# A change to a kernel

A Trainium2 kernel in Tile. Each change is traced through the code before it is run; then its result is given, and at the end why.

## The inputs

From the reference program:

~~~python
D_MODEL = 1024
BATCH = 1
SEQ = 2048
DEPTH = 1
D_MIX = D_MODEL
GDN_HEADS = 4
GDN_DK = 128
GDN_DV = 128
GDN_CHUNK = 64
CONV_K = 4
A_LOG_MIN = 1.0
A_LOG_MAX = 8.0
DIFF_HEADS = 4
DIFF_D = 64
ROPE_THETA = 10000.0
Q_BLOCK = 128
LAMBDA_STD = 0.1
EPS = 1e-6
SUBLN_EPS = 1e-5
GDN_QK = GDN_HEADS * GDN_DK
GDN_V = GDN_HEADS * GDN_DV
DIFF_QK = DIFF_HEADS * 2 * DIFF_D
DIFF_V = DIFF_HEADS * 2 * DIFF_D
SPLIT_SIZES = (GDN_QK, GDN_QK, GDN_V, GDN_V, GDN_HEADS, GDN_HEADS,
               DIFF_QK, DIFF_QK, DIFF_V, DIFF_V)
D_IN_PROJ = sum(SPLIT_SIZES)
CONV_CH = 2 * GDN_QK + GDN_V
kernel_name = "hybrid_gdn_diffattn_parallel_heads"
_drawn_inputs = setup_inputs
def setup_inputs(seed: int = 0) -> dict:
    key = jax.random.key(seed)
    ks = jax.random.split(key, 16)
    nrm = lambda k, shape, std: jax.random.normal(k, shape, jnp.float32) * std
    return {
        "x": jax.random.normal(ks[0], (BATCH, SEQ, D_MODEL), jnp.float32),
        "w_norm": 1.0 + nrm(ks[1], (DEPTH, D_MODEL), 0.02),
        "w_in": nrm(ks[2], (DEPTH, D_MODEL, D_IN_PROJ), D_MODEL ** -0.5),
        "conv_w": nrm(ks[3], (DEPTH, CONV_K, CONV_CH), CONV_K ** -0.5),
        "a_log": jnp.log(jax.random.uniform(ks[4], (DEPTH, GDN_HEADS), jnp.float32, A_LOG_MIN, A_LOG_MAX)),
        "dt_bias": nrm(ks[5], (DEPTH, GDN_HEADS), 0.1),
        "gdn_norm_w": 1.0 + nrm(ks[6], (DEPTH, GDN_DV), 0.02),
        "q_norm_w": 1.0 + nrm(ks[7], (DEPTH, DIFF_D), 0.02),
        "k_norm_w": 1.0 + nrm(ks[8], (DEPTH, DIFF_D), 0.02),
        "lambda_q1": nrm(ks[9], (DEPTH, DIFF_D), LAMBDA_STD),
        "lambda_k1": nrm(ks[10], (DEPTH, DIFF_D), LAMBDA_STD),
        "lambda_q2": nrm(ks[11], (DEPTH, DIFF_D), LAMBDA_STD),
        "lambda_k2": nrm(ks[12], (DEPTH, DIFF_D), LAMBDA_STD),
        "subln_w": 1.0 + nrm(ks[13], (DEPTH, 2 * DIFF_D), 0.02),
        "w_out": nrm(ks[14], (DEPTH, D_MIX, D_MODEL), D_MIX ** -0.5),
    }
def setup_inputs(seed=0):
    import zlib
    import numpy as np
    out = dict(_drawn_inputs(seed))
    spreads = {}
    factors = {'w_norm': 2.973,
     'dt_bias': 8.0,
     'gdn_norm_w': 27.946,
     'q_norm_w': 8.0,
     'k_norm_w': 8.0,
     'lambda_q1': 28.092,
     'lambda_k1': 42.113,
     'lambda_k2': 26.976,
     'subln_w': 34.266,
     'lambda_q2': 8.0}
    for name, (base, spread) in spreads.items():
        noise = np.random.default_rng([zlib.crc32(name.encode()), seed]).standard_normal(out[name].shape)
        drawn = base * np.exp(spread * noise) if base else spread * noise
        out[name] = __import__('jax').numpy.asarray(drawn.astype(out[name].dtype))
    for name, factor in factors.items():
        out[name] = (out[name] * factor).astype(out[name].dtype)
    return out
~~~

## The kernel

This version passes the check below. Parts that the changes do not touch are left out, as marked.

~~~python
import math
from contextlib import ExitStack
import concourse.bass as bass
import concourse.tile as tile
from concourse import mybir
from concourse._compat import with_exitstack
F32 = mybir.dt.float32
F32R = mybir.dt.float32r
BF16 = mybir.dt.bfloat16
AF = mybir.ActivationFunctionType
ALU = mybir.AluOpType
AX = mybir.AxisListType
PSUM = bass.MemoryType.PSUM
DRAM = bass.MemoryType.DRAM
P = 128
S = 2048
D = 1024
KT = D // P
H = 4
EPS = 1e-6
SUBLN_EPS = 1e-5
FLT_MAX = 3.4028234e38
LAM_INIT = 0.8 - 0.6 * math.exp(-0.3 * 0)
COL_QA, COL_KA, COL_VA, COL_ZA, COL_BA = 0, 512, 1024, 1536, 2048
COL_QB, COL_KB, COL_VB, COL_ZB = 2056, 2568, 3080, 3592
HALF = 1024
TB = 512
NC = S // P
class Flow:
    class Engine:
        def __init__(self, flow, engine, name):
            self.flow, self.engine, self.name = flow, engine, name
# ... lines 33 to 77 left out
        self.end, self.t, self.last = 0.0, 0.0, None
# ... lines 79 to 82 left out
    def signal(a, b):
        if a is None:
            return 0
        if a == b:
            return {"DVE": 130, "ACT": 150, "POOL": 100}.get(a, 0)
        return 280 if b == "PE" else 200 if a == "PE" else 80 if a == "POOL" else 160
    def after(self, b):
        return self.end + self.signal(self.last, b)
    def op(self, engine, ns, reads=()):
        if engine != self.last:
            self.t = self.after(engine)
            self.last = engine
        elif self.wrote in reads:
            self.t = max(self.t, self.after(engine))
        s = max(self.free[engine], self.t)
        if self.lock:
            for a, b in self.locks["POOL" if engine == "DVE" else "DVE"]:
                if a <= s < b:
                    s = b
            self.locks[engine] = self.locks[engine][-7:] + [(s, s + ns)]
        self.free[engine] = s + ns
        self.busy[engine] += ns
        self.end = max(self.end, s + ns)
    def mm(self, out, lhsT, rhs, **kw):
        n = math.prod(rhs.shape[1:])
        rows, parts = {F32: (2, 2)}.get(lhsT.dtype, (1, 1))
        share = 0.5 if lhsT.dtype == F32R and lhsT.shape[0] == 64 else 1
        mode = tuple(128 if d > 64 else 64 if d > 32 else 32 for d in (lhsT.shape[0], lhsT.shape[-1]))
        if mode != self.mode:
            self.op("PE", 93)
            self.mode = mode
        ns = rows * n / 2.4 + (4 if parts > 1 else 11 if n < 512 else 16)
        self.passes(parts, max(ns * share, 52), (lhsT.shape[-1] / 1.2 + 2) * share)
        return self.nc.tensor.matmul(out=out, lhsT=lhsT, rhs=rhs, **kw)
    def passes(self, parts, ns, load):
        self.op("PE", max(0, load - self.under) + (parts - 1) * max(ns, load) + ns)
        self.under = ns
    def tr(self, out, in_, identity):
        if self.mode != (128, 128):
            self.op("PE", 93)
            self.mode = (128, 128)
        self.passes(1, 110, 109)
        return self.nc.tensor.transpose(out=out, in_=in_, identity=identity)
    def dma(self, out, in_, run=1024, by="SP", **kw):
        if by == "SP":
            if len(self.dmas) > 7:
                self.free["SP"] = max(self.free["SP"], self.dmas[-8])
            self.op("SP", 475)
        else:
            self.op(by, 60)
            self.end += 415
        s = max(self.free["DMA"], self.end + 650)
        self.free["DMA"] = s + 4 * math.prod(out.shape) / 250 * (2 if run < 512 else 1)
        (self.nc.sync if by == "SP" else self.nc.scalar).dma_start(out=out, in_=in_, **kw)
        if by == "SP":
            self.dmas.append(self.free["DMA"] + 1200)
        return self.free["DMA"] + 1200
    def ring(self, name, n, t=0.0):
        self.rings[name] = [t] * n
    def release(self, name):
        self.rings[name].append(self.after("PE"))
    def pick(self, **cost):
        return min(cost, key=lambda e: max(self.free[e], self.after(e)) + cost[e])
    def on(self, name):
        return {"ACT": self.scalar, "DVE": self.vector, "POOL": self.gpsimd}[name]
    def add(self, gen, priority):
        self.streams.append([priority, 0.0, gen, "PE", None, None])
    def step(self, s, start):
        self.end, self.t, self.last, self.wrote = start, start, None, None
        self.stream = s
        ring, held = s[5], False
        if ring is not None:
            held = ring[0] == "+"
            ring = ring.lstrip("+")
            q = self.rings[ring]
            q.remove(min(q))
        for y in s[2]:
            engine, wait, cond, s[5] = y if len(y) == 4 else (*y, None)
            s[3], s[4] = engine, cond
            if wait is None:
                wait = self.signal(self.last, engine)
            s[1] = wait if callable(wait) else max(start, self.end + wait)
            break
        else:
            self.streams.remove(s)
        if ring is not None and not held:
            self.release(ring)
    def run(self):
        for s in list(self.streams):
            self.step(s, 0.0)
        while self.streams:
            best = None
            for s in self.streams:
                if s[4] is not None and not s[4]():
                    continue
                start = s[1]() if callable(s[1]) else s[1]
                if s[3] == "PE":
                    start += self.slack
                start = max(start, self.free[s[3]])
                if s[5] is not None:
                    q = self.rings.get(s[5].lstrip("+"))
                    if not q:
                        continue
                    start = max(start, min(q))
                key = (round(start / 100), s[0])
                if best is None or key < best[0]:
                    best = (key, s, start)
            assert best is not None, "no piece can go on"
            self.step(best[1], best[2])
@with_exitstack
def hybrid_kernel(ctx: ExitStack, tc: tile.TileContext, x, w_norm, w_in, conv_w, a_log, dt_bias,
# ... lines 194 to 200 left out
    const = ctx.enter_context(tc.tile_pool(name="const", bufs=1))
    dram = ctx.enter_context(tc.tile_pool(name="dram", bufs=1, space=DRAM))
    def r(ap):
        return ap.bitcast(F32R)
    def f(ap):
        return ap.bitcast(F32)
    gdx = [dram.tile([4, P, H, 4, P], F32, name=f"gdx{i}") for i in range(4)]
    l_s = [dram.tile([8, P, H, 192], F32, name=f"l_s{i}") for i in range(2)]
    d_s = [dram.tile([P, 2, 1024], F32, name=f"d_s{i}") for i in range(2)]
    qk_s = [[dram.tile([P, 2, S], F32, name=f"qk{i}_{h}") for h in range(H)] for i in range(2)]
    v_s = [[dram.tile([S, 2 * P], F32, name=f"v{i}_{j}") for j in range(2)] for i in range(2)]
    za_s = dram.tile([S, 512], F32, name="za_s")
    zb_s = [dram.tile([P, S], F32, name=f"zb_s{h}") for h in range(H)]
    o_s = dram.tile([P, 2 * H, S], F32, name="o_s")
    part = dram.tile([S, D], F32, name="part")
    hx_s = [[dram.tile([P, KT, TB], F32, name=f"hx{i}_{j}") for j in range(2)] for i in range(2)]
    fl = Flow(nc)
    mm, tr, dma = fl.mm, fl.tr, fl.dma
    act, dve, pool = fl.scalar, fl.vector, fl.gpsimd
    PE, AC, DV, PO, SP = (("PE", None, None), ("ACT", None, None), ("DVE", None, None), ("POOL", None, None),
                          ("SP", None, None))
    NOW = -5000
    ident = const.tile([P, P], F32, name="ident")
    mhalf = const.tile([P, 1], F32, name="mhalf")
    nc.vector.memset(mhalf, -0.5)
    phalf = const.tile([P, 1], F32, name="phalf")
    nc.vector.memset(phalf, 0.5)
    hist = const.tile([P, 12, 3], F32, name="hist")
    nc.vector.memset(hist, 0.0)
    le_blk = const.tile([P, P + 4], F32, name="le_blk")
    le, blk = le_blk[:, :P], le_blk[:, P:]
    gt = const.tile([P, P], F32R, name="gt")
    cw = const.tile([P, 4, 12], F32, name="cw")
    gnw = const.tile([P, P], F32, name="gnw")
    sub = const.tile([P, 1], F32, name="sub")
    dtb = const.tile([P, H], F32, name="dtb")
    alog = const.tile([P, H], F32, name="alog")
    lams = const.tile([P, 2], F32, name="lams")
    wqk = const.tile([P, 2, 64], F32, name="wqk")
    wng = const.tile([P, 2, 64], F32, name="wng")
    ab = const.tile([P, NC, 8], F32, name="ab")
    lsc = const.tile([P, 2], F32, name="lsc")
    lrec = [const.tile([P, 2, 2], F32, name=f"lrec{i}") for i in range(2)]
    eps_s = const.tile([P, 1], F32, name="eps_s")
    thr = const.tile([P, 1], F32, name="thr")
    names = ("beta", "nbeta", "eg", "neg_eg", "egr", "egl", "ghi", "glo", "sv", "iv")
    stat = [{n: const.tile([P, H, 8], F32, name=f"{n}{i}") for n in names} for i in range(2)]
    tmp = [const.tile([P, H, 8], F32, name=f"tmp{i}") for i in range(3)]
    le_ = const.tile([P, 2], F32, name="le_")
    negl = const.tile([P, 1], F32, name="negl")
    sg = const.tile([P, 1], F32, name="sg")
    ea = const.tile([P, H], F32, name="ea")
    c_done = [0]
    T_C = 9000
    pl, pr_ = ExitStack(), ExitStack()
    def tp_(stack, name, side, bufs=1, **kw):
        return stack.enter_context(tc.tile_pool(name=name, bufs=bufs, side=side, reuse_waits="tile", **kw))
    wk = tp_(pl, "wk", "left")
    wp = tp_(pl, "wp", "left", 2)
    hn = tp_(pl, "hn", "left", 2)
    ps_i = tp_(pl, "ps_i", "left", 3, space=PSUM)
    ps_x = tp_(pl, "ps_x", "left", 2, space=PSUM)
    ga = tp_(pr_, "ga", "right")
    ps_g = tp_(pr_, "ps_g", "right", 3, space=PSUM)
    for name, n in (("I", 3), ("X", 2), ("G", 3)):
        fl.ring(name, n)
    def bcast(src):
        return src[0:1, :].to_broadcast([P, src.shape[1]])
    def consts():
        yield "SP", T_C, None
        dma(out=gnw, in_=bcast(gdn_norm_w))
        c_done[0] = 1
        t0 = ga.tile([P, 1024], F32, name="fsX", tag="fsX")
# ... lines 274 to 278 left out
        todo += [(lamv[:, i], bcast(w)) for i, w in enumerate((lambda_q1, lambda_k1, lambda_q2, lambda_k2))]
        todo += [(wqk[:, 0], bcast(q_norm_w)), (wqk[:, 1], bcast(k_norm_w))]
        yield "PE", (lambda: t_c), None, "G"
        tp = ps_g.tile([P, P], F32, name="psg")
        tr(out=tp[:, :48], in_=ct[:48], identity=ident[:48, :48])
        yield DV
        dve.tensor_copy(out=cw.rearrange("p i c -> p (i c)"), in_=tp[:, :48])
        c_done[0] = 2
        for o, i in todo:
            yield "SP", NOW, lambda: n_xl[0] >= XC
            t_c = dma(out=o, in_=i)
        yield SP
        fl.op("SP", 475)
        nc.sync.dma_start(out=sub, in_=subln_w[0].rearrange("(p o) -> p o", o=1), allow_slow_non_contiguous=True)
        yield "DVE", (lambda: t_c + 2000), None
        dve.tensor_copy(out=gt, in_=gt_)
        dve.tensor_scalar(out=sub, in0=sub, scalar1=1.0 - LAM_INIT, scalar2=None, op0=ALU.mult)
        for i in range(2):
            dve.tensor_tensor(out=lamp[:, i], in0=lamv[:, 2 * i], in1=lamv[:, 2 * i + 1], op=ALU.mult)
# ... lines 298 to 301 left out
    GA, GD_, GQ, GV, GZ = range(5)
# ... lines 303 to 307 left out
    passes = [(0, g_za[::-1] + g_gd), (1, g_za[::-1] + g_gd + g_at + g_zb), (0, g_at + g_zb)]
    groups = [(ip, half, kind, arg) for ip, (half, gs) in enumerate(passes) for kind, arg in gs]
    def cols(kind, arg):
        if kind == GA:
            return [(COL_ZA + 256 * arg, 256)] + ([(COL_BA, 8)] if arg == 0 else [])
        if kind == GD_:
            return [((COL_QA, COL_KA, COL_VA)[c] + h * P, P) for c, h in arg]
        if kind == GQ:
            return [(COL_QB + arg * P, P), (COL_KB + arg * P, P)]
        return [((COL_VB if kind == GV else COL_ZB) + 256 * arg, 256)]
    NW, NX5, NXB, NTI, NLR = 264, 3, 2, 5, 4
    W = {}
    w_done = [0]
    HX = {}
    x_ready = [{} for _ in range(6)]
    x_used = [0] * 6
    t_wr, t_wd = [0.0, 0.0], [0.0] * len(groups)
    def w_stream():
        for gi, (ip, half, kind, arg) in enumerate(groups):
            rng = cols(kind, arg)
            n = sum(c for _, c in rng)
            if gi == 1:
                fl.stream[0] = 2
            wrs = []
            for kh in range(2):
                yield "SP", (lambda: t_wr[kh]), lambda: n_xl[0] >= (1 + kh, XW)[gi] if gi < 2 else True
                wr = wk.tile([P, 4, NW], F32, name="wr", bufs=2)
                o = 0
                for c0, c in rng:
                    t = dma(out=wr[:, :, o:o + c],
                            in_=w_in[kh * 512:(kh + 1) * 512, c0:c0 + c].rearrange("(k p) c -> p k c", p=P))
                    o += c
                wrs.append((wr, t))
            wh = wl = None
            for kh in range(2):
                wr, t = wrs[kh]
                k4 = slice(kh * 4, kh * 4 + 4)
                yield "SP", NOW, lambda: w_done[0] > gi - 2
                t = max(t, t_wd[gi - 2] if gi > 1 else 0)
                e = min(("ACT", 96 + 3.3 * n), ("DVE", 69 + 2.1 * n), key=lambda a: max(fl.free[a[0]], t) + a[1])[0]
                yield e, (lambda: t), None
                if kh == 0:
                    wh = wp.tile([P, KT, NW], F32R, name="wh")
                    wl = wp.tile([P, KT, NW], F32R, name="wl")
                if e == "ACT":
                    act.activation(wh[:, k4, :n], wr[:, :, :n], AF.Copy)
                else:
                    dve.tensor_copy(out=wh[:, k4, :n], in_=wr[:, :, :n])
                e = WL[gi * 2 + kh] if gi < 2 else fl.pick(DVE=4.2 * n, POOL=8.5 * n)
                yield e, None, None
                fl.on(e).tensor_tensor(out=wl[:, k4, :n], in0=wr[:, :, :n], in1=f(wh[:, k4, :n]), op=ALU.subtract)
                t_wr[kh] = fl.after("SP")
                W[gi] = (wh, wl, *W.get(gi, ())[2:], fl.after("PE"))
    t_xu = [0.0] * 6
    XW = 8
    XC = 8
    WL = ("DVE", "DVE", "DVE", "DVE")
    PX = (2, 0)
    live5, t_5, t_wn, n_xl = [0], [0.0], [], [0]
    wnb = []
    xq, x_buf = {}, [(0.0, "wk")] * NXB
    def x_load():
        for n in range(16):
            def best():
                b = x_buf + ([(t_5[0], "ga")] if live5[0] < NX5 else [])
                return min(b) if b else None
            yield "SP", (lambda: best()[0]), best
            bf = best()
            if bf[1] == "wk":
                x_buf.remove(bf)
                xt = wk.tile([P, D], F32, name="xt", bufs=NXB)
            else:
                live5[0] += 1
                xt = ga.tile([P, D], F32, name="x5", bufs=NX5)
            n_xl[0] += 1
            t_x = []
            for hs in ([slice(0, TB), slice(TB, D)] if n == 0 else [slice(0, D)]):
                t_x.append(dma(out=xt[:, hs], in_=x[n * P:(n + 1) * P, hs]))
            xq[n] = (xt, t_x[0], bf[1])
            if n == 0:
                for i in range(2):
                    wnb.append(wk.tile([P, TB], F32, name="wnb", tag=f"t1_{i}"))
                    t_wn.append(dma(out=wnb[i], in_=bcast(w_norm)[:, i * TB:(i + 1) * TB]))
                dma(out=ident, in_=c_ident)
    xs = {}
    def warm():
        z = ga.tile([P, TB], BF16, name="fsT", tag="fsT")
        nc.gpsimd.memset(z, 0.0)
        ps = ps_g.tile([P, TB], F32, name="psg")
        for _ in range(N_WARM):
            nc.tensor.matmul(out=ps, lhsT=z[:, :P], rhs=z, start=True, stop=True)
    N_WARM = 14
    def x_scale(par, of):
        for n in range(par, 16, of):
            early = n < 8
            yield "ACT", (lambda: xq[n][1]), (lambda: n in xq and n_xs[0] == n), "G" if early else "X"
            n_xs[0] += 1
            xt, t_x, kind = xq.pop(n)
            junk = ps_g.tile([P, TB], F32, name="psg") if early else ps_x.tile([P, TB], F32, name="tp")
            ssq = wk.tile([P, 2], F32, name=f"ssqx{par}")
            for i in range(2):
                if i and n == 0:
                    yield "ACT", (lambda: t_x + 4 * P * TB / 360), None
                act.activation(junk, xt[:, i * TB:(i + 1) * TB], AF.Square, scale=D ** -0.5,
                               accum_out=ssq[:, i:i + 1])
            yield PO
            rs = wk.tile([P, 1], F32, name=f"rsx{par}")
            pool.tensor_scalar(out=rs, in0=ssq[:, 0:1], scalar1=ssq[:, 1:2], scalar2=EPS, op0=ALU.add, op1=ALU.add)
            pool.tensor_tensor(out=rs, in0=rs, in1=mhalf, op=ALU.pow)
            t_r, t_s = fl.after("DVE"), []
            for i in range(2):
                yield "DVE", (lambda: max(t_r, t_wn[i])), None
                hs = slice(i * TB, (i + 1) * TB)
                dve.scalar_tensor_tensor(out=xt[:, hs], in0=xt[:, hs], scalar=rs, in1=wnb[i], op0=ALU.mult,
                                         op1=ALU.mult)
                t_s.append(fl.after("PE"))
                xs[n] = (xt, t_s, kind)
    n_xs, n_xt = [0], [0]
    def x_split(par, of):
        for n in range(par, 32, of):
            inst, t, kh = n // 8, n // 2 % 4, n % 2
            yield ("PE", (lambda: max(xs[n // 2][1][n % 2], t_xu[inst - 2] if inst > 1 else 0, t_hx[inst - 2] if inst > 1 else 0)),
                   (lambda: n // 2 in xs and len(xs[n // 2][1]) > n % 2 and n_xt[0] == n and (inst < 2 or x_used[inst - 2])), "+X")
            n_xt[0] += 1
            xt, _, kind = xs[n // 2]
            if inst not in HX:
                HX[inst] = (hn.tile([P, KT, TB], F32R, name="hh"), hn.tile([P, KT, TB], F32R, name="hl"))
            hh, hl = HX[inst]
            tp = ps_x.tile([P, 4, P], F32, name="tp")
            for k in range(4):
                tr(out=tp[:, k], in_=xt[:, (kh * 4 + k) * P:(kh * 4 + k + 1) * P], identity=ident)
            if kh and kind == "wk":
                x_buf.append((fl.after("SP"), kind))
            elif kh:
                live5[0] -= 1
                t_5[0] = max(t_5[0], fl.end)
            tk = (slice(None), slice(kh * 4, kh * 4 + 4), slice(t * P, (t + 1) * P))
            yield AC
            act.activation(hh[tk], tp, AF.Copy)
            yield DV
            dve.tensor_tensor(out=hl[tk], in0=tp, in1=f(hh[tk]), op=ALU.subtract)
            fl.release("X")
            x_ready[inst][t] = max(x_ready[inst].get(t, 0), fl.after("PE"))
            if kh:
                xs.pop(n // 2)
                x_done.add((inst, t))
    x_done = set()
    def hx_store():
        for i in range(2):
            yield "SP", (lambda: max(x_ready[i].values())), lambda: all((i, t) in x_done for t in range(4))
            for kh in range(2):
                for j in range(2):
                    yield "SP", NOW, lambda: w_done[0] >= HXW + 3 * (4 * i + 2 * kh + j) // 4
                    t_hx[i] = dma(out=hx_s[i][j][:, kh * 4:kh * 4 + 4], in_=f(HX[i][j][:, kh * 4:kh * 4 + 4]))
    t_hx = [0.0] * 2
    HXW = 2
    x_late = [0.0] * 6
    def hx_load():
        for i in range(2):
            yield "SP", (lambda: max(t_xu[i + 2], t_hx[i])), lambda: x_used[i + 2]
            hx = (hn.tile([P, KT, TB], F32, name="hh"), hn.tile([P, KT, TB], F32, name="hl"))
            HX[i + 4] = tuple(r(h[:, :, :]) for h in hx)
            for kh in range(2):
                for j in range(2):
                    yield "SP", NOW, None
                    t = dma(out=hx[j][:, kh * 4:kh * 4 + 4], in_=hx_s[i][j][:, kh * 4:kh * 4 + 4])
                if kh == 0:
                    x_ready[i + 4] = {n: t for n in range(4)}
                x_late[i + 4] = t
            x_done.update((i + 4, n) for n in range(4))
    epi = []
    def in_jobs():
        jobs = []
        for gi, (ip, half, kind, arg) in enumerate(groups):
            for tb in range(2):
                if kind == GA and (arg == 0 or gi == 0):
                    js = [[t] for t in range(4)]
                elif kind in (GA, GQ, GV):
                    js = [[2 * t, 2 * t + 1] for t in range(2)]
                else:
                    js = [c for c in range(2)]
                jobs += [(gi, tb, what) for what in js]
        last = [gi for gi in range(len(groups) - 1) if groups[gi + 1][0] != groups[gi][0]] if SWAP else []
        return sorted(jobs, key=lambda a: (a[0], 0) if a[0] not in last and a[0] + 1 not in last else
                      (a[0] + (a[0] + 1 in last) - 1, a[1]))
    SWAP = True
    def in_proj():
        KS = 2
        jobs = in_jobs()
        g_end = {gi: n for n, (gi, _, _) in enumerate(jobs)}
        x_end = {groups[gi][0] * 2 + tb: n for n, (gi, tb, _) in enumerate(jobs)}
        for ji, (gi, tb, what) in enumerate(jobs):
            ip, half, kind, arg = groups[gi]
            inst = ip * 2 + tb
            tok_major = isinstance(what, list)
            need = what if tok_major else range(4)
            yield ("PE", (lambda: max(W[gi][2], *(x_ready[inst][t] for t in need))),
                   (lambda: gi in W and all((inst, t) in x_done for t in need)), "+I")
            ps = ps_i.tile([P, 512], F32, name="psi")
            wh, wl = W[gi][:2]
            hh, hl = HX[inst]
            n = NW if kind == GA and arg == 0 else 256
            first = True
            for it, t in enumerate(what if tok_major else [what]):
                for k0 in range(0, KT, KS):
                    if not first:
                        if k0 == KT // 2:
                            yield "PE", (lambda: max(x_late[inst], W[gi][3])), lambda: len(W[gi]) == 4
                        else:
                            yield "PE", NOW, None
                    first = False
                    for k in range(k0, k0 + KS):
                        st, sp = k == 0, k == KT - 1
                        if tok_major:
                            o = ps[:, it * 256:it * 256 + n]
                            ts_ = slice(t * P, (t + 1) * P)
                            mm(out=o, lhsT=hh[:, k, ts_], rhs=wh[:, k, :n], start=st, stop=False)
                            mm(out=o, lhsT=hh[:, k, ts_], rhs=wl[:, k, :n], start=False, stop=False)
                            mm(out=o, lhsT=hl[:, k, ts_], rhs=wh[:, k, :n], start=False, stop=sp)
                        else:
                            cs_ = slice(t * P, (t + 1) * P)
                            mm(out=ps, lhsT=wh[:, k, cs_], rhs=hh[:, k], start=st, stop=False)
                            mm(out=ps, lhsT=wh[:, k, cs_], rhs=hl[:, k], start=False, stop=False)
                            mm(out=ps, lhsT=wl[:, k, cs_], rhs=hh[:, k], start=False, stop=sp)
            epi.append((ps, ip, half, tb, kind, arg, what, fl.end))
            if x_end[inst] == ji:
                x_used[inst] = 1
                t_xu[inst] = fl.end
            if g_end[gi] == ji:
                w_done[0] = gi + 1
                t_wd[gi] = fl.after("ACT")
    n_epi = [0]
    n_conv, t_conv = [[0] * H for _ in range(3)], [[0.0] * H for _ in range(3)]
# ... lines 541 to 545 left out
    NJ = len(in_jobs())
    def epilogue(par, of):
        t_f = 0.0
        for n in range(par, NJ, of):
            yield "ACT", -5000, lambda: len(epi) > n
            ps, ip, half, tb, kind, arg, what, t_end = epi[n]
            epi[n] = None
            t0 = half * 8 + tb * 4
            ts_ = slice(t0 * P, (t0 + 4) * P)
            raw = lambda shape, dt=F32: wk.tile(shape, dt, name=f"raw{par}")
            acc = lambda shape, dt=F32: wk.tile(shape, dt, name=f"acc{par}")
            yield "ACT", (lambda: max(t_end + 200, t_f)), lambda: (c_done[0] > (kind == GD_) + 2 * (kind in (GQ, GZ))
                                                                     and (kind != GQ or ip in tabs))
            if kind == GA:
                nt = len(what)
                tt = t0 + what[0]
                zt = acc([P, 2 * nt, P])
                act.activation(zt.rearrange("p a b -> p (a b)"), ps[:, :256 * nt], AF.Silu)
                t_z = fl.end
                if arg == 0:
                    yield "DVE", NOW, None
                    dve.tensor_copy(out=ab[:, tt, :], in_=ps[:, 256:264])
                    n_ab[half] += 1
                fl.release("I")
                yield "POOL", (lambda: t_z + 160), None
                pool.tensor_tensor(out=zt, in0=zt, in1=gnw[:, None, :].to_broadcast([P, 2 * nt, P]), op=ALU.mult)
                yield "SP", None, None
                t_f = dma(out=za_s[tt * P:(tt + nt) * P, 256 * arg:256 * (arg + 1)].rearrange("(t p) c -> p t c", p=P),
                    in_=zt.rearrange("p (t a) b -> p t (a b)", t=nt))
                n_za[half][arg] += nt
            elif kind == GD_:
# ... lines 577 to 579 left out
                ac = acc([P, TB])
                act.activation(rw[:, 3:], ps, AF.Copy)
                yield AC
                act.activation(ac, ps, AF.Copy, scale=cw[:, 3, ci:ci + 1])
                fl.release("I")
                yield "DVE", None, lambda: n_hist[ci] == half * 2 + tb
# ... lines 586 to 588 left out
                for j in range(3):
                    if j:
                        yield DV
                    dve.scalar_tensor_tensor(out=ac, in0=rw[:, j:j + TB], scalar=cw[:, j, ci:ci + 1], in1=ac,
                                             op0=ALU.mult, op1=ALU.add)
# ... lines 594 to 598 left out
            elif kind == GQ:
# ... lines 600 to 604 left out
                t1 = wk.tile([P, 2, 2, 2, 64], F32, name=f"t1_{par}")
# ... lines 606 to 618 left out
                rq = wk.tile([P, 8], F32, name=f"rqx{par}")
# ... lines 620 to 630 left out
                tp = ps_x.tile([P, 2, 2, P], F32, name="tp")
# ... lines 632 to 670 left out
    def tables():
        for ip, half in ((1, 1), (2, 0)):
            yield "SP", (lambda: t_tab[0]), lambda: c_done[0] == 3 and ((3, 3) in x_done if ip == 1 else n_q[1] == 16)
            cs = wk.tile([P, 2, 8, 32], F32, name="cs", tag="t1_0")
# ... lines 675 to 677 left out
            tabC = wk.tile([P, 8, 2, 64], F32, name="tabC", tag="xt", bufs=NXB)
            tabS = wk.tile([P, 8, 2, 64], F32, name="tabS", tag="xt", bufs=NXB)
# ... lines 680 to 687 left out
    def scalars():
# ... lines 689 to 703 left out
        for half in range(2):
# ... lines 705 to 729 left out
            ps = ps_g.tile([P, 3, 32], F32, name="psg")
# ... lines 731 to 747 left out
    def gdn_decay():
        for n, (sg_, qd, h) in enumerate(a_blocks):
# ... lines 750 to 752 left out
            gm = ga.tile([P, 2, 4, P], F32, name="fsX", tag="fsX")
# ... lines 754 to 758 left out
            pe = ps_g.tile([P, 4, P], F32, name="psg")
# ... lines 760 to 765 left out
            ee = ga.tile([P, 4, P], F32, name="ee", bufs=2)
# ... lines 767 to 773 left out
    def gdn_a(par):
        pr2 = slice(par * 2, par * 2 + 2)
        for n, (sg_, qd, h) in enumerate(a_blocks):
# ... lines 777 to 780 left out
            ql = ga.tile([P, 2, 2, P], F32, name="qk_a", bufs=2)
# ... lines 782 to 784 left out
            qh = ga.tile([P, 2, 2, P], F32R, name="qk_h", bufs=2)
# ... lines 786 to 790 left out
            pk = ps_g.tile([P, 2, 2, P], F32, name="psg")
# ... lines 792 to 803 left out
            AL = ga.tile([P, 2, 320], F32, name="AL", bufs=2)
            L, R, A = AL[:, :, :P], AL[:, :, P:192], AL[:, :, 192:]
            ssk = ga.tile([P, 2], F32, name=f"ssk{par}")
            sn = ga.tile([P, 2], F32, name=f"sn{par}")
# ... lines 808 to 813 left out
            sr = ga.tile([P, 2], F32, name=f"sr{par}")
# ... lines 815 to 837 left out
    def gdn_fs():
        for sg_ in range(2):
            yield "SP", (lambda: t_a[sg_]), lambda: n_a[sg_] == 4 * H
            X = ga.tile([P, 32, 32], F32, name="fsX", tag="fsX")
            T = ga.tile([P, 32, 32], F32, name="fsT", tag="fsT")
            Wf = ga.tile([P, 256], F32, name="fsW", tag="AL", bufs=2)
# ... lines 844 to 863 left out
    def gdn_comp():
        for ib in range(4):
            for hp in range(2):
                yield "SP", (lambda: t_fs[ib // 2]), lambda: n_fs[0] > ib // 2 and n_T[0] >= 8 * ib - 1 + hp
                comp[hp] = ga.tile([P, 2, 4, 2, 32], F32, name=f"comp{hp}")
                for h in range(2 * hp, 2 * hp + 2):
                    for a in range(4):
                        r0 = h * 32 + a * 8 + ib % 2 * 4
                        t_comp[hp] = dma(out=comp[hp][a * 32:(a + 1) * 32, h % 2].rearrange("p c t i -> p (c t) i"),
                                         in_=d_s[ib // 2][r0:r0 + 4].rearrange("c t (j i) -> j (c t) i", i=32), run=32)
                    yield "SP", NOW, None
                n_comp[hp] += 1
    def gdn_load():
        for c in range(NC):
            for hp in range(2):
                yield "SP", (lambda: max(t_a[c // 8], t_5[0])), (lambda: live5[0] < NX5 and n_a[c // 8] == 4 * H
                                                    and min(n_conv[2]) > c // 4)
                t = ga.tile([P, 2, 4, P], F32, name="x5", bufs=NX5)
                live5[0] += 1
                t_x = dma(out=t.rearrange("p h s t -> p (h s t)"),
                          in_=gdx[c // 4][c % 4, :, 2 * hp:2 * hp + 2].rearrange("p h s t -> p (h s t)"))
                x5t[hp, c] = (t, t_x)
    def gdn_b():
        for c, hp in units_b:
            sg_, c8 = c // 8, c % 8
            st = stat[sg_]
            if c not in ssq_t:
                ssq_t[c] = ga.tile([P, 4], F32, name="ssq", bufs=3)
            ssq = ssq_t[c]
            for hh in range(2):
# ... lines 894 to 897 left out
                if hh == 0:
                    kv = ga.tile([P, 2, 2, P], F32, name=f"kv{hp}")
                pk = ps_g.tile([P, 3, P], F32, name="psg")
# ... lines 901 to 913 left out
    LR, live_l, t_l = {}, [0], [0.0]
    Tt, n_T = {}, [0]
    def gdn_load_l():
        for c, hp in units_b:
            yield "SP", (lambda: max(t_a[c // 8], t_l[0])), lambda: live_l[0] < NLR and n_a[c // 8] == 4 * H
            live_l[0] += 1
            t = ga.tile([P, 2, P], F32, name="lr", bufs=NLR)
            LR[hp, c] = (t, dma(out=t, in_=l_s[c // 8][c % 8, :, 2 * hp:2 * hp + 2, 64:192]))
    def gdn_inv():
        yield "POOL", NOW, lambda: n_fs[0] > 0
        z1 = ga.tile([P, 2, 2, 32], F32, name="z1")
        z2 = ga.tile([P, 2, 64], F32, name="z2")
        Tns = [ga.tile([P, 2, 64], F32, name=f"Tn{i}") for i in range(2)]
# ... lines 927 to 930 left out
        for k in range(-1, len(units_b) + 2):
            ua, ub, ud, ue = (unit(k + 1 - i) for i in range(4))
            if ub is not None:
# ... lines 934 to 936 left out
                T = Tt[hp, c] = ga.tile([P, 2, P], F32, name="Ti", bufs=NTI)
# ... lines 938 to 948 left out
            ps = ps_g.tile([P, 2, 224], F32, name="psg")
# ... lines 950 to 997 left out
    def gdn_scan(h):
        St, t_S = None, 0.0
        hp, hh = h // 2, h % 2
        for c in range(NC):
            st, c8 = stat[c // 8], c % 8
            sc = lambda n: st[n][:, h, c8:c8 + 1]
            if St is not None:
                yield "PE", (lambda: t_S), (lambda: (hp, c) in prep), "+G"
                x5, kv = prep[hp, c]
                p4_ = ps_g.tile([P, P], F32, name="psg")
# ... lines 1008 to 1010 left out
                rr = ga.tile([P, P], F32, name=f"rr{h}")
# ... lines 1012 to 1023 left out
            p5_ = ps_g.tile([P, P], F32, name="psg")
            mm(out=p5_, lhsT=T, rhs=rr, start=True, stop=True)
            yield AC
            vh = ga.tile([P, P], F32, name=f"vh{h}")
# ... lines 1028 to 1031 left out
            if c < NC - 1:
                yield "PE", None, None, "+G"
                p7_ = ps_g.tile([P, P], F32, name="psg")
                mm(out=p7_, lhsT=kd, rhs=vh, start=True, stop=True)
                Sn = ga.tile([P, P], F32, name=f"S{h}", bufs=2)
# ... lines 1037 to 1045 left out
            if c not in og_t:
                og_t[c] = ga.tile([P, H, P], F32, name="og")
                sso_t[c] = ga.tile([P, H], F32, name="sso", bufs=2)
            o = og_t[c][:, h]
            p6_ = ps_g.tile([P, 2, P], F32, name="psg")
# ... lines 1051 to 1054 left out
            else:
# ... lines 1056 to 1059 left out
                o1 = ga.tile([P, P], F32, name="o1")
# ... lines 1061 to 1076 left out
    def gdn_out():
        for c in range(NC):
            tok = slice(c * P, (c + 1) * P)
            yield "SP", (lambda: t_out[0]), lambda: n_za[c // 8][0] == 8 and n_za[c // 8][1] == 8
            zt = ga.tile([P, H, P], F32, name="zt", tag="zt")
# ... lines 1082 to 1084 left out
            rs = ga.tile([P, H], F32, name="rs")
# ... lines 1086 to 1098 left out
            po = ps_g.tile([P, H, P], F32, name="psg")
# ... lines 1100 to 1102 left out
            ot = ga.tile([P, H, P], F32, name="ot_b", tag="zt")
# ... lines 1104 to 1109 left out
    B = {}
    def gdn_end():
# ... lines 1112 to 1115 left out
        t = B["pw"].tile([P, TB], F32, name="wr2", bufs=2)[:, :P]
        t_m = dma(out=t, in_=c_mask)
        for n, dt in (("mask", BF16), ("ident", BF16), ("ones", F32)):
            B[n] = B["pw"].tile([P, P], dt, name=f"{n}_b")
# ... lines 1120 to 1136 left out
        fl.tables = {}
        fl.slack = SL1
    SL0, SL1 = 300, 200
    fl.slack = SL0
    NTH = 4
    WAYS = ("AAP", "PAP",)
    EW = (1.1, 1.0, 1.4)
    CB = 2048
    expd = {}
    PR = (4, 3, 1, 0, 2, 1, 0, 0, 6, 3)
    NS = (3, 2, 2, 3)
    LIM = {"T": 2, "O": 1, "P": 2}
    banks = {k: 0 for k in LIM}
    def bank(k):
        banks[k] += 1
        return B["ps"].tile([P, TB], F32, name="psb")
    def unbank(k):
        banks[k] -= 1
        fl.release("B")
    NP0, NP1, NK, NV, NQ = 5, 3, 5, 4, 2
    CW, NPS = 2 * TB, 2
    live = [0, 0]
    ptiles, tasks, sums = {}, {}, {}
    KK, QQ, VV, TT = {}, {}, {}, {}
# ... lines 1161 to 1166 left out
    def kv_due(half, h, c):
        return 16 * half + 4 * h + max(0, 2 * c - 4 * half)
    def k_load():
        for n, (half, h, c) in enumerate(kv_chunks):
            yield "SP", (lambda: t_kq[0]), lambda: "kv" in B and n - k_free[0] < NK and u_now[0] >= kv_due(half, h, c) - 3
            ts_ = slice(c * TB, (c + 1) * TB)
            t = B["kv"].tile([P, 2, TB], F32, name="kk", bufs=NK)
            for i in range(2):
                t_k = dma(out=t[:, i], in_=qk_s[i][h][:, 1, ts_])
            KK[half, h, c] = (t, t_k)
    def q_load():
        for u, (h, b) in enumerate(units):
            yield "SP", (lambda: t_kq[0]), lambda: "const" in B and u - q_free[0] < NQ and n_qk[h] == 8
            t = B["pw"].tile([P, 2, 256], F32, name="QQ", bufs=NQ)
            qs = slice(b * 256, (b + 1) * 256)
            for i in range(2):
                t_q = dma(out=t[:, i], in_=qk_s[i][h][:, 0, qs])
            QQ[h, b] = (t, t_q)
    def v_load():
        for n, (half, h, c) in enumerate(kv_chunks):
            yield "SP", (lambda: t_vf[0]), lambda: "kv" in B and n - v_free[0] < NV and u_now[0] >= kv_due(half, h, c) - 2
            ts_ = slice(c * TB, (c + 1) * TB)
            V = []
            for i in range(2):
                t = B["kv"].tile([P, 4, P], F32, name=f"v{i}", bufs=NV)
                t_v = dma(out=t, in_=v_s[i][h // 2][ts_, (h % 2) * P:(h % 2 + 1) * P]
                          .rearrange("(t p) d -> p t d", p=P))
                V.append(t)
            VV[half, h, c] = (V, t_v)
    jobs = [(u, ti, c) for u, (h, b) in enumerate(units) for ti in range(2) for c in range(0, (2 * b + ti) // 4 + 1, 2)]
    n_job = [0]
    def att_scores(par, of):
        for n in range(par, len(jobs), of):
# ... lines 1200 to 1217 left out
            for c in cs_:
                w = min(TB, (qi + 1) * P - c * TB)
                k = KK[half, h, c][0]
                ps = B["ps_s"].tile([P, 2, TB], F32, name="pss")
# ... lines 1222 to 1230 left out
            if c0 == 0:
                for m in range(2):
                    live[m] += 1
                    tasks[i_t, m] = [at.tile([P, 8], F32, name=f"nm{m}", bufs=(NP0, NP1)[m]),
                                     at.tile([P, S], F32, name=f"p{m}", bufs=(NP0, NP1)[m]), 0, 0.0]
                sums[i_t] = at.tile([P, 2], F32, name="sm", bufs=NP1 + 1)
# ... lines 1237 to 1269 left out
    def way_cost(way, w):
        return {"ADd": (190 + .84 * w, 130 + 1.04 * w, 0), "PDd": (0, 130 + 1.04 * w, 150 + 1.66 * w),
                "DDd": (0, 260 + 1.56 * w, 0), "ADP": (190 + .84 * w, 130 + .52 * w, 150 + 2.1 * w),
                "PDP": (0, 130 + .52 * w, 300 + 3.76 * w), "DDP": (0, 260 + 1.04 * w, 150 + 2.1 * w),
                "AAP": (380 + 1.67 * w, 0, 150 + 2.1 * w), "PAP": (190 + .84 * w, 0, 300 + 3.76 * w)}[way]
    def att_combine(par, of):
        for n in range(par, H * NC, of):
# ... lines 1277 to 1280 left out
            sc = at.tile([P, 2], F32, name=f"sc{par}")
# ... lines 1282 to 1318 left out
    def att_tr(par, of):
        for n in range(par, len(steps), of):
            h, b, kp = steps[n]
            yield "PE", (lambda: max(ptiles[h, 2 * b + i][1] for i in range(2))), (
                lambda: n_step[0] == n and live_t[0] < NTH and banks["T"] < LIM["T"]
                and all((h, 2 * b + i) in ptiles for i in range(2))), "+B"
# ... lines 1325 to 1327 left out
            PP = [ptiles[h, 2 * b + i][0] for i in range(2)]
# ... lines 1329 to 1339 left out
            th = at.tile([P, 2, 256], F32R, name="th2", bufs=NTH)
            tl = at.tile([P, 2, 256], F32R, name="tl2", bufs=NTH)
# ... lines 1342 to 1351 left out
    def att_mm():
        for h, b in units:
            for kp in range(b + 1):
# ... lines 1355 to 1358 left out
                V = VV[b // 4, h, kp // 2][0]
# ... lines 1360 to 1375 left out
    def att_norm():
        for n in range(H * 8):
# ... lines 1378 to 1381 left out
            zb = at.tile([P, 256], F32, name="zb", bufs=2)
# ... lines 1383 to 1386 left out
            sq = at.tile([P, 256], F32, name="sq2")
# ... lines 1388 to 1410 left out
    def out_weights():
        for g, n2 in [(g, n2) for g in range(2) for n2 in range(2)]:
            yield "SP", (lambda: t_oh[n2]), lambda: "const" in B and n_oh[n2] == 16 * g
            at = B["pw"]
            woh = at.tile([P, 4, TB], F32R, name=f"woh{n2}")
            wol = at.tile([P, 4, TB], F32R, name=f"wol{n2}")
            ns = slice(n2 * TB, (n2 + 1) * TB)
            for k in range(4):
                yield "SP", (lambda: t_w2[k % 2]), None
                wr = at.tile([P, TB], F32, name="wr2", bufs=2)
                t_w = dma(out=wr, in_=w_out[(g * 4 + k) * P:(g * 4 + k + 1) * P, ns])
                yield "ACT", (lambda: t_w), None
                act.activation(woh[:, k], wr, AF.Copy)
                yield PO
                pool.tensor_tensor(out=wol[:, k], in0=wr, in1=f(woh[:, k]), op=ALU.subtract)
                t_w2[k % 2] = fl.after("SP")
            wo[g, n2] = (woh, wol, fl.after("PE"))
    NO, NX, OLP = 3, 3, 8
    OO = {}
    XR = {}
    t_om, t_xs = [0.0] * 32, [0.0] * 32
    def out_load():
        for n in range(32):
# ... lines 1434 to 1438 left out
            at = B["pw"]
            tok = slice(t * P, (t + 1) * P)
            of_ = at.tile([P, 4, P], F32, name="of", bufs=2)
            t_o = dma(out=of_, in_=o_s[:, g * 4:g * 4 + 4, tok])
            yield "ACT", (lambda: t_o), None
            oh = at.tile([P, 4, P], F32R, name="oh", bufs=NO)
            ol = at.tile([P, 4, P], F32R, name="ol", bufs=NO)
            act.activation(oh, of_, AF.Copy)
            yield PO
            pool.tensor_tensor(out=ol, in0=of_, in1=f(oh), op=ALU.subtract)
            OO[n] = (oh, ol, fl.after("PE"))
    def out_x():
        for n in range(32):
            g, t = n // 16, n % 16
            yield "SP", (lambda: t_xs[n - NX] if n >= NX else 0), (
                lambda: "at" in B and n_part[0] > n - NX and n < n_omm[0] + NX)
            xr = B["at"].tile([P, D], F32, name="xr", bufs=NX)
            XR[n] = (xr, dma(out=xr, in_=(part if g else x)[t * P:(t + 1) * P, :]))
# ... lines 1457 to 1463 left out
    def out_mm():
        for n, n2 in out_jobs:
            g = n // 16
            for k in range(4):
# ... lines 1468 to 1473 left out
                else:
                    yield "PE", NOW, None
                mm(out=ps, lhsT=oh[:, k], rhs=woh[:, k], start=(k == 0), stop=False)
                mm(out=ps, lhsT=oh[:, k], rhs=wol[:, k], start=False, stop=False)
# ... lines 1478 to 1480 left out
            if n2:
                t_om[n] = fl.after("ACT")
                n_omm[0] += 1
            adds.append((n, n2, ps, fl.end))
    def out_add():
        for i in range(64):
            yield "DVE", NOW, lambda: len(adds) > i and adds[i][0] in XR
            n, n2, ps, t_e = adds[i]
            g, t = n // 16, n % 16
            ns = slice(n2 * 512, (n2 + 1) * 512)
            xr, t_x = XR[n]
            yield "DVE", (lambda: max(t_e + 200, t_x)), None
            dve.tensor_tensor(out=xr[:, ns], in0=ps, in1=xr[:, ns], op=ALU.add)
            unbank("P")
            if n2 or n == 31:
                yield SP
                ns = ns if n == 31 else slice(0, D)
                t_xs[n] = dma(out=(out if g else part)[t * P:(t + 1) * P, ns], in_=xr[:, ns])
            if n2:
                n_part[0] += 1
                XR.pop(n)
    NE, NXP = 3, 3
    for h in range(H):
        fl.add(gdn_scan(h), 0)
    fl.add(gdn_b(), 1)
    fl.add(gdn_inv(), 1)
    for gen, prio in ((gdn_load_l(), 0), (gdn_load(), 0), (gdn_fs(), 1), (gdn_comp(), 0), (gdn_decay(), 1), (gdn_a(0), 1), (gdn_a(1), 1), (scalars(), 1), (gdn_out(), 2), (gdn_end(), 0),
                      (w_stream(), 0), (x_load(), 2), *((x_scale(i, NXP), PX[0]) for i in range(NXP)),
                      *((x_split(i, 2), PX[1]) for i in range(2)), (hx_store(), 2), (hx_load(), 0), (consts(), 0), (tables(), 2),
                      (in_end(), 0), (in_proj(), 6)):
        fl.add(gen, prio)
    for par in range(NE):
        fl.add(epilogue(par, NE), 0)
    for gen in (q_load(), k_load(), out_x(), v_load()):
        fl.add(gen, 0)
    for gen, n, prio in ((att_scores, NS[0], PR[0]), (att_exp, NS[3], PR[1]), (att_combine, NS[1], PR[2]), (att_tr, NS[2], PR[3])):
        for par in range(n):
            fl.add(gen(par, n), prio)
    for gen, prio in ((att_mm(), PR[4]), (att_norm(), PR[5]), (out_weights(), PR[6])):
        fl.add(gen, prio)
    for gen, prio in ((out_load(), 0 if OLP else PR[7]), (out_mm(), PR[8]), (out_add(), PR[9])):
        fl.add(gen, prio)
    with tc.manual_schedule():
        warm()
        fl.run()
_INS = ['x', 'w_norm', 'w_in', 'conv_w', 'a_log', 'dt_bias', 'gdn_norm_w', 'q_norm_w', 'k_norm_w',
        'lambda_q1', 'lambda_k1', 'lambda_q2', 'lambda_k2', 'subln_w', 'w_out']
_OUTS = [((1, 2048, 1024), 'float32')]
def _constants(np):
    i = np.arange(P)
    inv = (10000.0 ** (-(np.arange(0, 64, 2, dtype=np.float32)) / np.float32(64)).astype(np.float64)).astype(np.float32)
    ang = (np.arange(S, dtype=np.float32)[:, None] * inv[None, :]).astype(np.float32).astype(np.float64)
    return [
        ("ident", np.eye(P, dtype=np.float32)),
        ("le_blk", np.concatenate([i[:, None] <= i[None, :], i[:, None] // 32 == np.arange(4)[None, :]], 1)
# ... lines 1536 to 1542 left out
def kernel(**inputs):
# ... lines 1544 to 1550 left out
    for name, a in [(n, _np.ascontiguousarray(inputs[n])) for n in _INS] + _constants(_np):
        arrays[f"in_{name}_dram"] = a
        args.append(nc.dram_tensor(f"in_{name}_dram", a.shape, _mybir.dt.from_np(a.dtype), kind="ExternalInput").ap())
    for i, (shape, dtype) in enumerate(_OUTS):
        dt = _mybir.dt.from_np(_np.dtype(dtype))
        args.append(nc.dram_tensor(f"out_{i}_dram", shape, dt, kind="ExternalOutput").ap())
    with _tile.TileContext(nc) as tc:
        hybrid_kernel(tc, *args)
    r = _run(nc, [arrays], core_ids=[0])
    got = tuple(r.results[0][f"out_{i}_dram"] for i in range(len(_OUTS)))
    return got[0]
~~~

## The check

Each version is built for the chip and then run in the instruction-level simulator with its race detector on. The run must end, and the outputs must be finite and agree with the reference within bounds. A version can fail by a data race, a semaphore race, a deadlock, NaN or inf, wrong values, a read of memory that it has not written, or a refusal by the build. The simulator fills memory that was never written with NaN and refuses most reads of bytes that still belong to an earlier tile. Tile gives a tile its slot at its first write; tiles of one tag take their slots in the order in which the code first writes them, while other ready work may be reordered; a deadlock over slots is found when the kernel is built.

## Change 1, to the kernel above

~~~diff
--- before.py
+++ after.py
@@ -213,7 +213,7 @@
     zb_s = [dram.tile([P, S], F32, name=f"zb_s{h}") for h in range(H)]
     o_s = dram.tile([P, 2 * H, S], F32, name="o_s")
     part = dram.tile([S, D], F32, name="part")
-    hx_s = [[dram.tile([P, KT, TB], F32, name=f"hx{i}_{j}") for j in range(2)] for i in range(2)]
+    hx_s = [dram.tile([P, KT, TB], F32, name=f"hx{i}") for i in range(2)]
     fl = Flow(nc)
     mm, tr, dma = fl.mm, fl.tr, fl.dma
     act, dve, pool = fl.scalar, fl.vector, fl.gpsimd
@@ -454,26 +454,40 @@
     x_done = set()
     def hx_store():
         for i in range(2):
-            yield "SP", (lambda: max(x_ready[i].values())), lambda: all((i, t) in x_done for t in range(4))
-            for kh in range(2):
-                for j in range(2):
-                    yield "SP", NOW, lambda: w_done[0] >= HXW + 3 * (4 * i + 2 * kh + j) // 4
-                    t_hx[i] = dma(out=hx_s[i][j][:, kh * 4:kh * 4 + 4], in_=f(HX[i][j][:, kh * 4:kh * 4 + 4]))
+            for k in range(0, KT, 2):
+                yield "POOL", (lambda: max(*x_ready[i].values(), t_5[0])), (
+                    lambda: all((i, t) in x_done for t in range(4)) and live5[0] < NX5 and n_xl[0] == 16
+                    and w_done[0] >= HXW + 3 * (4 * i + k // 2) // 4)
+                live5[0] += 1
+                t = ga.tile([P, 2, TB], F32, name="x5", bufs=NX5)
+                pool.tensor_tensor(out=t, in0=f(HX[i][0][:, k:k + 2]), in1=f(HX[i][1][:, k:k + 2]), op=ALU.add)
+                yield SP
+                t_hx[i] = dma(out=hx_s[i][:, k:k + 2], in_=t)
+                live5[0] -= 1
+                t_5[0] = max(t_5[0], t_hx[i])
     t_hx = [0.0] * 2
     HXW = 2
     x_late = [0.0] * 6
     def hx_load():
         for i in range(2):
             yield "SP", (lambda: max(t_xu[i + 2], t_hx[i])), lambda: x_used[i + 2]
-            hx = (hn.tile([P, KT, TB], F32, name="hh"), hn.tile([P, KT, TB], F32, name="hl"))
-            HX[i + 4] = tuple(r(h[:, :, :]) for h in hx)
+            hh = hn.tile([P, KT, TB], F32R, name="hh")
+            hx = hn.tile([P, KT, TB], F32, name="hl")
+            t_l = []
             for kh in range(2):
-                for j in range(2):
+                if kh:
                     yield "SP", NOW, None
-                    t = dma(out=hx[j][:, kh * 4:kh * 4 + 4], in_=hx_s[i][j][:, kh * 4:kh * 4 + 4])
+                t_l.append(dma(out=hx[:, kh * 4:kh * 4 + 4], in_=hx_s[i][:, kh * 4:kh * 4 + 4]))
+            for kh in range(2):
+                k4 = slice(kh * 4, kh * 4 + 4)
+                yield "ACT", (lambda: t_l[kh]), None
+                act.activation(hh[:, k4], hx[:, k4], AF.Copy)
+                yield DV
+                dve.tensor_tensor(out=r(hx[:, k4]), in0=hx[:, k4], in1=f(hh[:, k4]), op=ALU.subtract)
                 if kh == 0:
-                    x_ready[i + 4] = {n: t for n in range(4)}
-                x_late[i + 4] = t
+                    x_ready[i + 4] = {n: fl.after("PE") for n in range(4)}
+                x_late[i + 4] = fl.after("PE")
+            HX[i + 4] = hh, r(hx[:, :, :])
             x_done.update((i + 4, n) for n in range(4))
     epi = []
     def in_jobs():
~~~

### Trace

1. Hunks in order.
- `hx_s` shrinks from four DRAM tiles (hi and lo, two instances) to two `[P, KT, TB]` tiles.
- `hx_store` drops its DMAs straight from `HX[i][j]`. It now takes a ga tile of tag `x5`, adds hi and lo on POOL, and stores the sum with one DMA per k pair. Its gate gains `live5[0] < NX5` and `n_xl[0] == 16`, and it moves `live5` and `t_5`.
- `hx_load` loads the sum into the `hl` tile, copies it to an F32R `hh` on ACT, and subtracts in place on DVE. `HX[i + 4]` is now set at the end.

2. Operands and bytes. The `x5` tile `[P, 2, TB]` is 2*512*4 = 4096 bytes per partition, the same as `[P, D]` and `[P, 2, 4, P]`. All POOL operands are in SBUF, so the ban on GPSIMD touching PSUM is not met. The DMAs keep F32 on both sides and do not cast. Stores k = 0, 2, 4, 6 cover all eight k tiles; loads kh = 0, 1 read 0:4 and 4:8. The DRAM coverage closes.

3. Is the in-place subtract in `hx_load` in order? For kh = 0, ACT reads `hx[:, 0:4]` into `hh`, then DVE reads both and writes `r(hx[:, 0:4])` at the same elements. The ACT read is traced before the DVE write, so the tracker makes DVE wait. `in_proj` for instance 4 needs `x_done` with (4, t), filled only after both halves and after `HX[i + 4]` is set. This closes.

4. Is hi plus lo a faithful reload? `hl` was formed as `tp - f(hh)`, so the FP32 sum restores the value up to the rounding of `hl`, and the new split repeats the old one. No large error follows.

5. When does the new gate open? `n_xl[0] == 16` requires all sixteen x tiles to have been loaded. `x_load` draws from `x_buf`, with NXB = 2 entries, and from `live5[0] < NX5`, with NX5 = 3: five buffers in all. A buffer returns only in `x_split` at kh = 1 (`x_buf.append` or `live5[0] -= 1`).
First trips: x tiles 0 to 4 fill the five buffers. Tiles 0 to 7 belong to instances 0 and 1 (n = 0 to 15, `inst = n // 8`), and splitting them returns eight buffers. Thus at most 8 + 5 = 13 loads (tiles 0 to 12) can occur before tile 8 is split. Loads 13, 14 and 15 require tiles 8, 9 and 10 to be split.

6. What does splitting tile 8 involve? It is n = 16, inst = 2. The condition is `x_used[inst - 2]`, so `x_used[0]`; `t_hx[0]` enters only as a start time, initially 0.0, not as a condition. When it runs, `HX[2]` is made from `hn` (bufs 2), and `act.activation(hh[tk], tp, AF.Copy)` is its first write. Instances 0 and 1 hold the two slots of tag `hh`, so instance 2 must take the slot of instance 0.

7. Can the store of instance 0 be issued before that? In the former code its gates were `w_done >= 2, 2, 3, 4`. Pass 0 has two za groups ahead of the gd groups; its order is partly left out, but `cols` and twelve (c, h) columns in two-column groups give eight groups. With `SWAP`, groups 6 and 7 interleave by tb, and `x_used[0]` comes after tb 0 of group 7, when `w_done` is 6. So the former four DMA gates had opened before instance 0 ended.
Under the new code, the same thresholds are joined with `n_xl[0] == 16`. By step 5 that is false until tiles 8, 9 and 10 have been split. Therefore every `pool.tensor_tensor` reading `HX[0]` is written after the first writes of `HX[2]`, whatever the group details.

8. What does the x5 gate add? With sixteen loads made and `live5 < 3`, at most two ga and two wk buffers hold x tiles, so at least twelve tiles have been split: tile 11 also. `gdn_load` also takes x5, which can only tighten this. Hence at least eight split pieces of instance 2 (n = 16 to 23) precede the first hx add.

9. Follow the slot. A tile's release depends on all its accessors, the late POOL read of `HX[0]` included. The ACT write for n = 16 needs `HX[0]` released, so it waits for the POOL add. Could the add run early? It is written after loads 13 to 15, which need the buffers of tiles 8 to 10, read by transposes n = 16 to 21. Those transposes use `ps_x`, which has two buffers. n = 18 or later cannot write until a `tp` from n = 16 or 17 has been read by its ACT copy and DVE subtract. That ACT copy is the instruction that waits.

10. Does POOL truly stand behind this, rather than only Python order? The add's x5 slot comes from the x5 tag, whose tiles are first written in code order, loads of x tiles ahead of it. Any x5 load among the last ones waits on a buffer whose release is a blocked transpose. In front of the add on POOL are also the `rs` operations of later x tiles, which need their loads. The cycle is ACT copy of n = 16, POOL add of `HX[0]`, x buffer, PE transpose, `ps_x`, ACT copy.

11. Middle and last trips. `hx_load` for i = 0 is conditioned only on `x_used[2]`, and is not reached. The Flow generators themselves do not stall: `x_used[0]` needs no store, so emission continues and the fault appears at slot allocation.

12. Weighing. Arithmetic, shapes, DRAM coverage and the in-place split close. The fault that stands is the `n_xl[0] == 16` gate, which delays the reads of `HX[0]` beyond the reuse of its slot by `HX[2]`. It holds on every schedule, since five buffers cannot load sixteen tiles without splitting instance 2. The forecast is a slot deadlock found at build; a refusal of stale tile data would be the less likely form.

Verdict before the run: it deadlocks (chance of passing: 4 in 100).

### Result

The version deadlocked.

~~~text
DeadlockException: Deadlock detected!
Tile hh_1994 (needed by I-2017, InstActivation from kernel.py::66) is waiting for a slot of tag 'hh' (without tag= or offset=, a tile's tag is its name) of pool 'hn' (bufs=2); all of that tag's slots are held by hh_209, hh_418.
Tile tp_2036 (needed by I-2037, InstMatmult from kernel.py::125) is waiting for a slot of tag 'tp' (without tag= or offset=, a tile's tag is its name) of pool 'ps_x' (bufs=2); all of that tag's slots are held by tp_1996, tp_2003.
Tile xt_2057 (needed by I-2058, InstDMACopy from kernel.py::136) is waiting for a slot of tag 'xt' (without tag= or offset=, a tile's tag is its name) of pool 'wk' (bufs=2); all of that tag's slots are held by xt_2015, xt_574.
If the tiles on a line above must be live at the same time, raise bufs= for their tag or give some of them another tag.
  line 1571, in kernel: with _tile.TileContext(nc) as tc:
~~~

## Trying a fix

Steps 5 to 9 found it: hh_1994 is `HX[2]`, hh_209 and hh_418 are `HX[0]` and `HX[1]`, whose late POOL adds follow `n_xl[0] == 16`. Dropping that term needs an x5 slot reserved and `HX[2]`, `HX[3]` held until the adds are written.

~~~diff
--- before.py
+++ after.py
@@ -370,5 +370,5 @@
         for n in range(16):
             def best():
-                b = x_buf + ([(t_5[0], "ga")] if live5[0] < NX5 else [])
+                b = x_buf + ([(t_5[0], "ga")] if live5[0] < NX5 - (n > 7 and n_hxs[0] < 8) else [])
                 return min(b) if b else None
             yield "SP", (lambda: best()[0]), best
@@ -428,5 +428,6 @@
             inst, t, kh = n // 8, n // 2 % 4, n % 2
             yield ("PE", (lambda: max(xs[n // 2][1][n % 2], t_xu[inst - 2] if inst > 1 else 0, t_hx[inst - 2] if inst > 1 else 0)),
-                   (lambda: n // 2 in xs and len(xs[n // 2][1]) > n % 2 and n_xt[0] == n and (inst < 2 or x_used[inst - 2])), "+X")
+                   (lambda: n // 2 in xs and len(xs[n // 2][1]) > n % 2 and n_xt[0] == n
+                    and (inst < 2 or (x_used[inst - 2] and n_hxs[0] >= 4 * (inst - 1)))), "+X")
             n_xt[0] += 1
             xt, _, kind = xs[n // 2]
@@ -457,9 +458,10 @@
             for k in range(0, KT, 2):
                 yield "POOL", (lambda: max(*x_ready[i].values(), t_5[0])), (
-                    lambda: all((i, t) in x_done for t in range(4)) and live5[0] < NX5 and n_xl[0] == 16
+                    lambda: all((i, t) in x_done for t in range(4)) and live5[0] < NX5
                     and w_done[0] >= HXW + 3 * (4 * i + k // 2) // 4)
                 live5[0] += 1
                 t = ga.tile([P, 2, TB], F32, name="x5", bufs=NX5)
                 pool.tensor_tensor(out=t, in0=f(HX[i][0][:, k:k + 2]), in1=f(HX[i][1][:, k:k + 2]), op=ALU.add)
+                n_hxs[0] += 1
                 yield SP
                 t_hx[i] = dma(out=hx_s[i][:, k:k + 2], in_=t)
@@ -467,4 +469,5 @@
                 t_5[0] = max(t_5[0], t_hx[i])
     t_hx = [0.0] * 2
+    n_hxs = [0]
     HXW = 2
     x_late = [0.0] * 6
@@ -891,5 +894,5 @@
         for c in range(NC):
             for hp in range(2):
-                yield "SP", (lambda: max(t_a[c // 8], t_5[0])), (lambda: live5[0] < NX5 and n_a[c // 8] == 4 * H
+                yield "SP", (lambda: max(t_a[c // 8], t_5[0])), (lambda: live5[0] < NX5 and n_hxs[0] == 8 and n_a[c // 8] == 4 * H
                                                     and min(n_conv[2]) > c // 4)
                 t = ga.tile([P, 2, 4, P], F32, name="x5", bufs=NX5)
~~~

Four adds now precede `HX[2]` and eight precede `HX[3]`. Until the eighth, x tiles 8 onward leave one of three x5 slots free and `gdn_load` takes none, so the adds cannot starve; their last `w_done` threshold, 7, is met inside pass 0. No space is added. The risks are a changed order of pieces against left-out conditions, and a second fault in `hx_load`, which the build never cleared. Chance of passing: 82 in 100.

The patched version passed the check.

The run confirms that the patched version builds and passes the check; it was not run on a chip. The patch cures the fault: the adds no longer wait for sixteen loads. The change's single sum stays. It gives up some freedom: loads from tile 8 leave one `x5` slot, and `gdn_load` waits for all eight adds. No run tested either hunk, or the hold in `x_split`, alone, so "needs" is unproven. "Met inside pass 0" rests on left-out groups.

## Why change 1 failed

The deciding rule comes from the message and from Tile's releases: a slot of `hh` is free only after every accessor of its tile, so no read of `HX[0]` may wait, through its operands, its slots or its engine's order, for work that itself waits for the first write of `HX[2]`. Writing each such read before that write is the safe order, and the patch enforces it.

Before the change, the stores of instance 0 needed `w_done` of 2, 2, 3, 4 and no x buffer, so their gates opened ahead of that write. Taking an `x5` slot adds a second debt: the loads may not hold all three with tiles whose splits wait for that add.

On a chip. The build stops while the instructions are being ordered, so no program exists and nothing reaches a chip.

The trace in hindsight. The forecast of a slot deadlock at build was right. Step 5 decided it with 8 + 5 = 13 loads, and steps 7 and 9 carried it to the `hh` slot; recounted, 13 stands.

Step 7's order holds in the printed `in_jobs`: with eight groups, 6 and 7 interleave, so `x_used[0]` comes after group 7 tb 0 with `w_done` at 6, above instance 0's highest threshold of 4.

The eight groups rest on left-out lines. The first result settles the held `hh`, `tp` and `xt` slots, but not the add's place on POOL. The pass of the patched version agrees with the blamed gate, and also clears the reload and in-place split that steps 3 and 4 judged sound.

To carry over. When a store that reads a double-buffered tile gains a gate on a load count, count how many loads the buffers allow before that tile's slot is reused. Where the store also borrows one of the load buffers, check that the loads cannot take them all with tiles that are released only after the store.
